# A change to a kernel

A Trainium2 kernel in raw Bass. Each change is traced through the code before it is run; then its result is given, and at the end why.

## The inputs

From the reference program:

~~~python
D_MODEL = 1024
BATCH = 1
SEQ = 512
DEPTH = 1
DEC_BATCH = 8
DEC_SEQ = 4
PAST_LEN = 4096
PAGE_SIZE = 128
H_RET = 4
DK_RET = D_MODEL // H_RET
DV_RET = 2 * DK_RET
D_RET_QK = H_RET * DK_RET
D_RET_V = H_RET * DV_RET
RET_CHUNK = 128
ROPE_BASE = 10000.0
GN_EPS = 1e-5
D_RNN = 1536
RNN_BLOCK = 128
N_RNN_BLOCKS = D_RNN // RNN_BLOCK
CONV_W = 4
LRU_C = 8.0
D_FF = -(-8 * D_MODEL // (3 * 256)) * 256
RMS_EPS = 1e-6
IN_WIDTHS = (D_RET_QK, D_RET_QK, D_RET_V, D_RET_V, D_RNN, D_RNN)
N_IN = sum(IN_WIDTHS)
SPLITS = tuple(int(s) for s in np.cumsum(IN_WIDTHS)[:-1])
kernel_name = "retnet_rglru_parallel_gated_decoder_step"
~~~

The reference program's inputs, by name, type and shape:

~~~text
x_prompt: float32 [1, 512, 1024]
x_sample: float32 [8, 4, 1024]
state_ret: float32 [1, 8, 4, 256, 512]
state_rnn_h: float32 [1, 8, 1536]
state_rnn_conv: float32 [1, 8, 3, 1536]
c_prompt: float32 [1, 1024]
c_sample: float32 [8, 1024]
w_ada: float32 [1, 1024, 6144]
b_ada: float32 [1, 6144]
norm_pre_mix: float32 [1, 1024]
norm_post_mix: float32 [1, 1024]
norm_pre_ffn: float32 [1, 1024]
norm_post_ffn: float32 [1, 1024]
w_in: float32 [1, 1024, 9216]
ret_gn_w: float32 [1, 2048]
w_br_ret: float32 [1, 2048, 1024]
conv_w: float32 [1, 4, 1536]
conv_b: float32 [1, 1536]
w_rg_a: float32 [1, 12, 128, 128]
b_rg_a: float32 [1, 1536]
w_rg_x: float32 [1, 12, 128, 128]
b_rg_x: float32 [1, 1536]
lru_param: float32 [1, 1536]
w_br_rnn: float32 [1, 1536, 1024]
w_mgate: float32 [1, 1024, 2048]
b_mgate: float32 [1, 2048]
w_out: float32 [1, 1024, 1024]
w_ffn_in: float32 [1, 1024, 5632]
w_ffn_out: float32 [1, 2816, 1024]
~~~

## The kernel

This version passes the check below. Parts that the changes do not touch are left out, as marked.

~~~python
from contextlib import ExitStack
import math
import numpy as np
import concourse.bass as bass
from concourse import mybir
ALU = mybir.AluOpType
ACT = mybir.ActivationFunctionType
F32 = mybir.dt.float32
F32R = mybir.dt.float32r
P = 128
D = 1024
KD = D // P
SEQ = 512
NB = 8
TS = 4
NS = NB * TS
T = SEQ + NS
HALF = T // 2
NSEQ = 1 + NB
# ... lines 20 to 25 left out
FF = 2816
NF = FF // P
JT = SEQ // P
ET = DV // P
# ... lines 30 to 40 left out
CON = {}
# ... lines 42 to 47 left out
RAW = 2
# ... lines 49 to 51 left out
RING = 3
AHEAD = 2
COLS = 1024
# ... lines 55 to 57 left out
ADA_COLS = COLS // GROUPS
ROWS = 32
def gamma(h):
    return float(np.float32(1.0) - np.float32(2.0) ** np.float32(-5.0 - h))
class Plan:
    def __init__(self):
        self.slabs = []
        self.slab = {}
        self.tile = {}
        self.place = []
        self.kinds = {}
        self.ringed = []
        self.half_tile = {}
        self.steps = 0
        self.slab_end = {}
        self.tile_end = {}
        self.bank = {}
# ... lines 75 to 80 stand in the diff
        mine = self.kinds.setdefault(kind, [])
        self.place.append((kind, len(mine)))
        mine.append(len(self.slabs))
        if kind != "early":
            self.ringed.append(len(self.slabs))
        self.slabs.append((key, cols))
    def step(self, slab_key, tile_key=None):
        self.steps += 1
        if slab_key is not None:
            self.slab_end[self.slab[slab_key]] = self.steps
# ... lines 91 to 97 left out
        for side, key in enumerate(keys):
            self.half_tile[key] = (pair, side)
    def whole(self, key, parts, kt):
        self.add_tile(key)
        for i in range(parts):
            self.add_slab((*key, "w", i), kt[i] * P)
            self.step((*key, "w", i), key)
    def use_bank(self, key, b):
        self.bank[key] = (b, self.uses[b])
        self.uses[b] += 1
    def use_pair(self, key, p):
        self.pair[key] = (p, self.pair_uses[p])
        self.pair_uses[p] += 1
LAST_PARTS = (slice(0, 352), slice(352, T))
# ... lines 112 to 117 stand in the diff
    if h:
        after[("v", 0)].append("mean")
        after[("v", 2)].append("var")
        after.update({("br", 1): ["p0"], ("br", 3): ["sc", "b0"], ("br", 5): ["b1", "p1"], ("br", 7): ["o01", "b2"],
                      ("g", 0): ["b3", "o23", "p2"], ("g", 1): ["fs", "b4"], ("g", 2): ["b5", "p3"],
                      ("g", 3): ["b6", "os", "b7"]})
    else:
        after.update({("g", 0): ["p0", "sc", "b0"], ("g", 1): ["o01", "b1", "p1", "o2", "b2"],
# ... lines 126 to 135 left out
def later_slabs(m, part):
    first = 4 * m + 2 * part
# ... lines 138 to 148 left out
def make_plan():
    pl = Plan()
    ring = [0]
    def bank(key):
        pl.use_bank(key, 4 + ring[0] % 3)
        ring[0] += 1
    def block(b):
# ... lines 156 to 163 left out
        for half in range(2):
            bank(("mu", h, half))
    def var(h):
        for half in range(2):
# ... lines 168 to 212 left out
    for h in range(H):
        after = retention_units(h)
# ... lines 215 to 241 left out
    for name, m, half in held:
        pl.step((name, m, "w", 0), (name, m, half))
    for key in (("post", 0), ("pre2", 0), ("post", 1), ("pre2", 1)):
        bank(key)
    for half in range(2):
        for n in range(EARLY):
# ... lines 248 to 256 stand in the diff
    pl.add_tile(last)
    for i, n in enumerate(FO_PARTS):
        pl.add_slab((*last, "w", i), n * P)
    pl.step(None, (*last, 0))
    for i in range(len(FO_PARTS)):
        pl.step((*last, "w", i), (*last, 1))
    for half in range(2):
        bank(("post2", half))
    return pl
def slab_source(w, key):
# ... lines 267 to 284 left out
    return w["w_fo"][key[1], :, off:off + FO_PARTS[key[3]] * P]
def hybrid_layer_kernel(nc, w, out):
    pl = make_plan()
    def val(table, key):
        at, n = table[key]
        return slice(at, at + n)
    with ExitStack() as top:
        def sem(name):
            return top.enter_context(nc.semaphore(name))
# ... lines 294 to 299 stand in the diff
        w_hi = sb(top, "w_hi", [P, RING, COLS], F32R)
        w_lo = sb(top, "w_lo", [P, RING, COLS], F32R)
        vec = sb(top, "vec", [P, NVEC])
        con = sb(top, "con", [P, NCON])
        mod = sb(top, "mod", [P, 48, NSEQ])
# ... lines 305 to 371 left out
        turning = ExitStack()
        v3 = sb(turning, "v3", [P, ET, 3 * NS])
        k3 = sb(turning, "k3", [P, 2, 3 * NS])
        turning.close()
        f_out = pm[:, 0:2 * DV].rearrange("p (d e) -> p d e", d=2)
# ... lines 377 to 386 stand in the diff
        early_hi = sb(early, "early_hi", [P, 2 * EARLY, COLS], F32R)
        early_raw0 = sb(early, "early_raw0", [P, 4, COLS])
        sb(early, "first_a_lo", [P, (NF + EARLY) * T - EARLY * T - (2 * EARLY + 4) * COLS])
# ... lines 390 to 395 stand in the diff
        ffn.close()
        vec_in, con_in, rg_in = sem("vec_in"), sem("con_in"), sem("rg_in")
        x_loaded = [sem(f"x_loaded{i}") for i in range(4)]
        ada_in = [sem(f"ada_in{i}") for i in range(FIRST_BLOCKS * KD)]
        late_in = [sem(f"late_in{i}") for i in range(ADA_RING)]
        raw_in = [sem(f"raw_in{i}") for i in range(RAW)]
        early_in = [sem(f"early_in{i}") for i in range(2 * EARLY)]
        cosin_in, dec_in, xres_in = sem("cosin_in"), sem("dec_in"), sem("xres_in")
# ... lines 404 to 407 left out
        hi_ready, lo_ready = sem("hi_ready"), sem("lo_ready")
        multiplied = sem("multiplied")
        taken = [sem(f"taken{i}") for i in range(2)]
        bank_full = {b: sem(f"bank_full{b}") for b in (4, 5, 6, 7)}
        bank_free = {b: sem(f"bank_free{b}") for b in (4, 5, 6, 7)}
# ... lines 413 to 422 left out
        mo_ready, half_gated = sem("mo_ready"), sem("half_gated")
        xsq_ready, h_scaled = sem("xsq_ready"), sem("h_scaled")
        modulated, h_hi_ready, h_ready = sem("modulated"), sem("h_hi_ready"), sem("h_ready")
# ... lines 426 to 430 left out
        scanned, last_saved, y_ready = sem("scanned"), sem("last_saved"), sem("y_ready")
        q_ready, k_ready, qc_ready = sem("q_ready"), sem("k_ready"), sem("qc_ready")
        k3_ready, v3_ready = sem("k3_ready"), sem("v3_ready")
        vst_ready, kst_ready = sem("vst_ready"), sem("kst_ready")
# ... lines 435 to 440 stand in the diff
        def ccol(name, i=0, n=None, rows=P):
            a, k = CON[name]
            n = k if n is None else n
            return con[0:rows, a + i:a + i + n]
        def halves(ap):
            return ap.rearrange("p (a c) -> p a c", a=2)
        def out_tile(key):
            p = pl.tile[key] % 2
            return ps[:, 2 * p:2 * p + 2, 0:HALF]
        def out_part(part):
            n = LAST_PARTS[part].stop - LAST_PARTS[part].start
            return ps[:, 2 * (pl.tile[("fo", KD - 1)] % 2) + part, 0:n]
        def out_half(key):
            pair, side = pl.half_tile[key]
# ... lines 455 to 460 stand in the diff
            return slice(half * HALF, HALF if half == 0 else SEQ)
        def parts_of(i):
            kind, n = pl.place[i]
            if kind == "early":
                return early_hi[:, n, :], early_lo[:, n, :], None
            r = pl.ringed.index(i)
            return w_hi[:, r % RING, :], w_lo[:, r % RING, :], pl.ringed[r - RING] if r >= RING else None
        def samples(ap):
            return ap[:, SEQ:T].rearrange("p (b t) -> p b t", t=TS)
        def wait_tile(eng, key):
            eng.wait_ge(multiplied, pl.tile_end[key])
        def took(key):
            return taken[pl.tile[key] % 2], pl.tile[key] // 2 + 1
        def wait_took(eng, key):
            eng.wait_ge(*took(key))
# ... lines 476 to 506 left out
        def scores(j):
            at = sum(SEQ - i * P for i in range(j))
# ... lines 509 to 524 left out
        block = top.enter_context(nc.Block())
        @block.sync
        def _(sp):
            nxt = [0]
            late = [0]
            def load_late(n):
                while late[0] < n:
# ... lines 532 to 534 left out
                    if j >= ADA_RING:
                        sp.wait_ge(late_used, j - ADA_RING + 1)
# ... lines 537 to 539 left out
            def load_to(s):
                while nxt[0] <= s and nxt[0] < len(pl.slabs):
                    i = nxt[0]
                    key, cols = pl.slabs[i]
                    place, loaded, _, last = raw_slab(i)
                    if last is not None:
                        sp.wait_ge(lo_ready, last + 1)
                    sp.dma_start(place[:, 0:cols], slab_source(w, key)).then_inc(loaded, 16)
                    nxt[0] += 1
            def load_x(i):
                sp.dma_start(x_in[:, 2 * i:2 * i + 2, :], w["x"][:, 2 * i:2 * i + 2, :]).then_inc(x_loaded[i], 16)
            sp.dma_start(con[:], w["con"]).then_inc(con_in, 16)
            load_x(0)
            sp.dma_start(vec[:], w["vec"]).then_inc(vec_in, 16)
            for i in range(1, 4):
                load_x(i)
            for n in range(FIRST_BLOCKS * KD):
                if n == KD:
                    load_to(pl.slab[("gr", 0, "w", 0)])
                sp.dma_start(ada_raw[:, n, :], w["w_ada"][n // KD, n % KD]).then_inc(ada_in[n], 16)
            load_to(pl.slab[("gr", 1, "w", 0)])
            sp.wait_ge(h_ready, KD)
            sp.wait_ge(c4_ready, 1)
            sp.dma_start(rg_w[:], w["w_rg"]).then_inc(rg_in, 16)
            def recurrences_done():
                sp.wait_ge(last_saved, NR)
                sp.wait_ge(tails_saved, NR)
                sp.wait_ge(y_ready, NR)
# ... lines 568 to 574 left out
            sp.dma_start(out["rnn"], rnn_out[:]).then_inc(stored, 16)
            load_to(pl.slab[("v", 0, 1, "w", 0)])
            rnn_memory_free(sp)
            sp.dma_start(cosin[:], w["cosin"]).then_inc(cosin_in, 16)
            for h in range(H):
                load_to(pl.slab[("k", h, 0, "w", 0)])
                if h:
                    wait_freed(sp, ("sc", h - 1, JT - 1))
                sp.dma_start(dec[:], w["dec"][h]).then_inc(dec_in, 16)
            load_to(pl.slab[("wo", KD - 2 * EARLY, "w", 0)])
# ... lines 585 to 590 stand in the diff
                for k in range(KD):
                    sp.wait_ge(y_done, KD * half + k + 1)
                    sp.dma_start(out["y"][:, k, cols], xr_[:, k, cols]).then_inc(stored, 16)
            sp.wait_ge(stored, 16 * (1 + 2 * KD))
        @block.tensor
        def _(pe):
# ... lines 597 to 600 left out
            def three_passes(dst, s, wcol, x_hi, x_lo, first, last):
                hi, lo, _ = parts_of(s)
                whi, wlo = hi[:, wcol:wcol + P], lo[:, wcol:wcol + P]
                for j, (a, b) in enumerate(((whi, x_hi), (whi, x_lo), (wlo, x_hi))):
                    for half in range(2):
                        mm = nc.tensor.matmul(dst[:, half, :], a, b[:, half * HALF:(half + 1) * HALF],
                                              start=first and j == 0, stop=last and j == 2)
                return mm
            def part_passes(dst, s, wcol, x_hi, x_lo, cols, first, last):
                hi, lo, _ = parts_of(s)
                whi, wlo = hi[:, wcol:wcol + P], lo[:, wcol:wcol + P]
# ... lines 612 to 619 stand in the diff
                    pe.wait_ge(lo_ready, s + 1)
# ... lines 621 to 626 stand in the diff
                    mm.then_inc(multiplied, 1)
                    if before_last is not None and i == len(parts) - 1:
                        before_last()
                    if after is not None:
                        after[i]()
            def take_bank(key):
                b, u = pl.bank[key]
                if u:
                    pe.wait_ge(bank_free[b], u)
# ... lines 636 to 641 left out
            def modulation(bank, k, slab, last):
                for g in range(GROUPS):
                    mm = nc.tensor.matmul(ps[g * ROWS:(g + 1) * ROWS, bank, 0:ADA_COLS], c_rows[:, k, :],
                                          slab[:, g * ADA_COLS:(g + 1) * ADA_COLS], start=k == 0, stop=k == KD - 1,
                                          skip_group_check=True)
# ... lines 647 to 680 left out
            def first_tiles(name, ks):
                key = (name, 0)
                s = pl.slab[(*key, "w", 0)]
                if ks[0] == 0:
                    claim(key)
                    pe.wait_ge(lo_ready, s + 1)
                for k in ks:
                    pe.wait_ge(h_ready, k + 1)
                    mm = three_passes(out_tile(key), s, k * P, h_hi[:, k, :], h_lo[:, k, :], k == 0, k == KD - 1)
                if ks[-1] == KD - 1:
                    mm.then_inc(multiplied, 1)
# ... lines 692 to 728 left out
            for m in range(KD):
# ... lines 730 to 737 left out
                project(("bn", m), BN_PARTS, y_hi, y_lo, y_ready if m == 0 else None, 0,
                        after=[lambda: modulate(0), lambda: modulate(1)],
                        before_last=(lambda b=b: turn_later(b)) if m and m % 2 == 0 else None)
            turn_later(ADA_BLOCKS - 1)
            def branch(h, m):
# ... lines 743 to 745 left out
                pe.wait_ge(lo_ready, s + 1)
# ... lines 747 to 751 left out
                mm.then_inc(multiplied, 1)
            def total(keys, src, ready, value):
                pe.wait_ge(ready, value)
# ... lines 755 to 798 left out
            def outputs(h, tiles):
# ... lines 800 to 803 left out
                for o in tiles:
                    dst, full = take_bank(("o", h, o))
                    for j in range(JT):
                        mm = nc.tensor.matmul(dst[:, j * P:SEQ], v_tok[:, j, o * P:(o + 1) * P],
                                              scores(j), start=j == 0, stop=j == JT - 1,
                                              skip_group_check=True)
# ... lines 810 to 819 left out
            def cross(h, pair):
# ... lines 821 to 827 left out
                for b in (2 * pair, 2 * pair + 1):
                    u = h * NB + b
                    for d in range(2):
                        g = 2 * (b % 2) + d
                        nc.tensor.matmul(ps[g * NS:(g + 1) * NS, 7, :], q_st[:, d, NS * b:NS * (b + 1)],
                                         state[:, u % STATES, d, :], start=pair == 0, stop=pair == NB // 2 - 1 and g > 0,
                                         skip_group_check=True)
# ... lines 835 to 846 left out
            def within_samples(h):
                wait_freed(pe, ("scs", h))
                wait_freed(pe, ("tvs", h))
                nc.tensor.matmul(ps[0:NS, 7, :], pms[:, :], v_raw[0:NS, :], start=False, stop=True,
                                 skip_group_check=True).then_inc(bank_full[7], 1)
# ... lines 852 to 881 left out
            for h in range(H):
                after = retention_units(h)
# ... lines 884 to 900 left out
            def claim_half(key):
                pair, side = pl.half_tile[key]
                if side == 0:
                    claim(pair)
                pe.wait_ge(lo_ready, pl.slab[(key[0], key[1], "w", 0)] + 1)
# ... lines 906 to 908 left out
            for i, key in enumerate(held_halves()):
# ... lines 910 to 914 left out
                mm.then_inc(multiplied, 1)
            add_squares(0, range(KD))
            total_part(("post", 1), cols_of(1), 2)
            for half in range(2):
                for n in range(EARLY):
# ... lines 920 to 922 left out
                    for k in range(KD):
                        if (half, n, k) == (0, EARLY - 1, 0):
                            add_squares(1, range(0, KD - 2))
                        if (half, n, k) == (0, EARLY - 1, 3):
                            add_squares(1, range(KD - 2, KD))
                        if n == 0:
                            pe.wait_ge(h_ready, KD * (1 + half) + k + 1)
                        for key in both:
# ... lines 931 to 942 stand in the diff
                k = 0
                for i, n in enumerate(FO_PARTS):
                    s = pl.slab[(*last, "w", i)]
                    pe.wait_ge(lo_ready, s + 1)
                    for j in range(n):
                        mm = part_passes(out_part(half), s, j * P, a_hi[:, k, :], a_lo[:, k, :], LAST_PARTS[half], k == 0,
                                         k == NF - 1)
                        k += 1
                    if half or i == len(FO_PARTS) - 1:
                        mm.then_inc(multiplied, 1)
# ... lines 953 to 956 left out
        def _(act):
# ... lines 958 to 961 left out
            def split_to(s):
                while nxt[0] <= s and nxt[0] < len(pl.slabs):
                    i = nxt[0]
                    cols = pl.slabs[i][1]
                    src, loaded, value, _ = raw_slab(i)
                    act.wait_ge(loaded, value)
# ... lines 968 to 973 stand in the diff
                split_to(pl.slab[(*key, "w", part)] + AHEAD)
            def evacuate(key, dst, func=ACT.Copy, **kw):
                wait_tile(act, key)
                do(A(halves(dst), out_tile(key), func, **kw), *took(key), wait=False)
            def hi_of_first(part):
                act.wait_ge(samples_ready, part + 1)
                for k in range(part * KD // 2, (part + 1) * KD // 2):
# ... lines 981 to 985 left out
                    do(A(h_hi[:, k, :], x_in[:, k, :], ACT.Copy), h_hi_ready, wait=False)
# ... lines 987 to 1008 left out
            for b in range(FIRST_BLOCKS):
                act.wait_ge(block_done, KD * (b + 1))
                do(A(ada_row0[:, b, :], ps[:, (2, 7)[b], 0:ADA_COLS], ACT.Copy), row_ready, wait=False)
# ... lines 1012 to 1033 left out
            def modulation_rows(b):
# ... lines 1035 to 1037 left out
                do(A(ada_row[:, :], ps[:, 4, 0:ADA_COLS], ACT.Copy), *pair_freed(("ad", b)), wait=False)
            act.wait_ge(h_ready, KD)
            for n in range(NR):
# ... lines 1041 to 1050 left out
                do(A(xp[:, n % 2, 3:3 + HALF], t[:, 0, :], ACT.Copy), wait=False)
                do(A(xp[:, n % 2, 3 + HALF:3 + SEQ], t[:, 1, 0:SEQ - HALF], ACT.Copy), wait=False)
                do(A(xs[:, n % 2, :, 3:3 + TS], t[:, 1, SEQ - HALF:HALF].rearrange("p (b t) -> p b t", t=TS),
                     ACT.Copy), *took(("xr", n)), wait=False)
# ... lines 1055 to 1079 left out
            def turned(key, dst, src, **kw):
                wait_full(act, key)
                do(A(dst, src, ACT.Copy, **kw), *freed(key), wait=False)
# ... lines 1083 to 1138 left out
            for h in range(H):
                after = retention_units(h)
# ... lines 1141 to 1160 left out
            for m in range(KD):
                split_to(pl.slab[("br", H - 1, m // 2, "w")] + AHEAD)
                act.wait_ge(mixed, m + 1)
                do(A(h_hi[:, m, :], acc[:, m, :], ACT.Copy), mix_hi_ready, wait=False)
            def gated(name, m, gate, added):
# ... lines 1166 to 1169 left out
                do(A(halves(sqn[:, m % 2, :]), t, ACT.Square), sq_ready, wait=False)
                do(A(mo[:, m, 0:HALF], t[:, 0, :], ACT.Copy, scale=gate[:, m, 0:1]), wait=False)
                do(A(mo[:, m, HALF:SEQ], t[:, 1, 0:SEQ - HALF], ACT.Copy, scale=gate[:, m, 0:1]), wait=False)
                do(A(mo[:, m, SEQ:T], t[:, 1, SEQ - HALF:HALF], ACT.Copy), *took((name, m)), wait=False)
            def gated_half(name, m, half, t, gate, added, read):
                wait_tile(act, (name, m, half))
                act.wait_ge(sq_added, added)
                do(A(sqn[:, m % 2, cols_of(half)], t, ACT.Square), sq_ready, wait=False)
                if half == 0:
                    do(A(mo[:, m, 0:HALF], t, ACT.Copy, scale=gate[:, m, 0:1]), *read, wait=False)
                    return
                do(A(mo[:, m, HALF:SEQ], t[:, 0:SEQ - HALF], ACT.Copy, scale=gate[:, m, 0:1]), wait=False)
                do(A(mo[:, m, SEQ:T], t[:, SEQ - HALF:HALF], ACT.Copy), *read, wait=False)
            def held_tile(m, half):
                key = ("wo", m, half)
                pair, side = pl.half_tile[key]
                read = took(pair) if side else (mo_ready, 1) if (m, half) == (KD - 1, 0) else (None, None)
# ... lines 1187 to 1189 left out
            def square_of_sum(half, k):
                act.wait_ge(x1_ready, KD * half + k + 1)
                do(A(x1_sq[:, k, :], xr_[:, k, cols_of(half)], ACT.Square), xsq_ready, wait=False)
            def hi_of_second(half, k):
# ... lines 1194 to 1199 stand in the diff
                    act.wait_ge(a_ready, EARLY * half + n - 1)
                do(A(a_tmp[:, n % 2, cols_of(half)], out_half(("fg", n, half)), ACT.Silu), half_gated, wait=False)
            act.wait_ge(mix_ready, KD)
            states_stored(act)
            for m in range(KD - len(HELD)):
                split_to(pl.slab[("wo", m + 2, "w", 0)])
                gated("wo", m, gate1, max(m - 2, 1) if m >= 2 else 0)
            split_to(pl.slab[("wo", KD - 1, "w", 0)])
            for m in HELD:
                held_tile(m, 0)
            std(("post",), 0, rsn, D, eps_rms)
            split_to(pl.slab[("fu", EARLY - 1, "w", 0)])
            x1 = iter(range(KD))
            for m, n in zip(HELD, (2, 3, 3)):
                held_tile(m, 1)
                for _ in range(n):
                    square_of_sum(0, next(x1))
            std(("pre2",), 0, rsn, D, eps_rms)
            std(("post",), 1, rsn, D, eps_rms)
# ... lines 1219 to 1224 stand in the diff
            silu_half(1, 0)
            for k in range(KD):
                hi_of_second(1, k)
            silu_half(2, 0)
# ... lines 1229 to 1239 stand in the diff
            ahead(("fo", KD - 1), 2)
            last = KD - 1
            for part, cols in enumerate(LAST_PARTS):
                t, end = out_part(part), min(cols.stop, SEQ)
                wait_tile(act, ("fo", last, part))
                act.wait_ge(sq_added, KD + KD - 3)
                do(A(sqn[:, last % 2, cols], t, ACT.Square), sq_ready, wait=False)
                do(A(mo[:, last, cols.start:end], t[:, 0:end - cols.start], ACT.Copy, scale=gate2[:, last, 0:1]),
                   *((None, None) if part else (mo_ready, 2)), wait=False)
# ... lines 1249 to 1253 left out
        def _(dve):
# ... lines 1255 to 1258 left out
            def split_to(s):
                while nxt[0] <= s and nxt[0] < len(pl.slabs):
                    i = nxt[0]
                    cols = pl.slabs[i][1]
                    dve.wait_ge(hi_ready, i + 1)
                    hi, lo, _ = parts_of(i)
                    V.tensor_tensor(lo[:, 0:cols], raw_slab(i)[0][:, 0:cols], hi[:, 0:cols].bitcast(F32),
                                    ALU.subtract).then_inc(lo_ready, 1)
                    nxt[0] += 1
            def ahead(key, part=0):
                split_to(pl.slab[(*key, "w", part)] + AHEAD)
# ... lines 1270 to 1276 left out
            def lo_of_input(first, x, k):
                dve.wait_ge(h_hi_ready, first + k + 1)
# ... lines 1279 to 1294 left out
            def add_bias(tile, src, g, n):
                per = ADA_COLS // P
                bias = vcol("b_ada", tile, per * n).rearrange("p (g j) -> p g j", j=per)
                parts = src[:, 0:ADA_COLS].rearrange("p (j g c) -> p g j c", j=per, c=ROWS)
# ... lines 1299 to 1304 left out
            def first_input(part):
                ks = slice(part * KD // 2, (part + 1) * KD // 2)
                dve.wait_ge(turned0, part + 1)
# ... lines 1308 to 1392 left out
            def rope(name, h, i):
# ... lines 1394 to 1400 left out
                else:
                    do(V.tensor_tensor(halves(rot[:, 0, :]), x, sin, ALU.mult), wait=False)
                    do(V.tensor_tensor(halves(rot[:, 1, :]), x, cos, ALU.mult), *took((name, h, 1)))
                    do(V.tensor_tensor(dst[:, 0, :], dst[:, 0, :], rot[:, 0, :], ALU.subtract), wait=False)
# ... lines 1405 to 1419 left out
            def add_tiles(h):
                wait_full(dve, ("os", h))
                parts = ps[:, pl.bank[("os", h)][0], :].rearrange("p (e g c) -> p e c g", e=ET, c=NS)
# ... lines 1423 to 1455 left out
            def mix_last(m):
# ... lines 1457 to 1461 left out
                do(V.tensor_tensor(acc[:, m, :], acc[:, m, :], ga, ALU.add), mixed, wait=False)
# ... lines 1463 to 1500 left out
            for h in range(H):
                after = retention_units(h)
# ... lines 1503 to 1547 left out
            def add_to_norm(ready, m, cols, signal):
                dve.wait_ge(sq_ready, KD + ready)
# ... lines 1550 to 1560 left out
            def add_normed(half, k, signal):
                y, x, r = (t[:, prompt_of(half)] for t in (mo[:, k, :], xr_[:, k, :], rsn))
                do(V.tensor_tensor(y, y, r, ALU.mult))
                do(V.tensor_tensor(x, x, y, ALU.add), signal, wait=False)
# ... lines 1565 to 1569 left out
            def second_input(half):
                at = prompt_of(half)
# ... lines 1572 to 1579 left out
            def product_half(n, half):
                key = ("fu", n, half)
                t = a_tmp[:, n % 2, cols_of(half)]
                dve.wait_ge(half_gated, EARLY * half + n + 1)
# ... lines 1584 to 1594 left out
            dve.wait_ge(xres_in, 16)
# ... lines 1596 to 1613 left out
            hs2 = mo[:, :, SEQ:T]
            do(V.tensor_tensor(hs2, xr_[:, :, SEQ:T], rsn[:, SEQ:T].unsqueeze(1).to_broadcast([P, KD, NS]), ALU.mult))
            do(V.tensor_tensor(all_samples(mo), all_samples(mo), for_samples(scale2), ALU.mult))
            do(V.tensor_tensor(all_samples(mo), all_samples(mo), for_samples(mod[:, 3 * KD:4 * KD, :]), ALU.add))
            do(V.tensor_copy(h_hi[:, :, SEQ:T], hs2))
            do(V.tensor_tensor(h_lo[:, :, SEQ:T], hs2, h_hi[:, :, SEQ:T].bitcast(F32), ALU.subtract))
            second_input(1)
            product_half(2, 0)
# ... lines 1622 to 1635 stand in the diff
                if m:
                    add_to_norm(first + m + 1, m, whole, sq_added)
            ahead(("fo", KD - 1), 2)
            def add_last(part, k):
                at = slice(LAST_PARTS[part].start, min(LAST_PARTS[part].stop, SEQ))
                y, x, r = mo[:, k, at], xr_[:, k, at], rsn[:, at]
                do(V.tensor_tensor(y, y, r, ALU.mult))
                do(V.tensor_tensor(x, x, y, ALU.add), y_done, wait=False)
            def one_over_last(part):
                wait_freed(dve, ("post2", part))
                r = rsn[:, LAST_PARTS[part]]
                do(V.reciprocal(r, r))
# ... lines 1648 to 1653 stand in the diff
                    add_to_norm(first + KD + 1, KD - 1, LAST_PARTS[1], norm_summed)
            wait_took(dve, ("fo", KD - 1))
            one_over_last(1)
            samples_normed(gate2)
            for k in range(KD):
                add_last(1, k)
        @block.gpsimd
        def _(pool):
# ... lines 1662 to 1677 left out
            pool.wait_ge(h_ready, KD)
# ... lines 1679 to 1716 left out
            for h in range(H):
# ... lines 1718 to 1729 left out
                for b in range(NB):
# ... lines 1731 to 1737 left out
                    lo = slice(2 * NS, 3 * NS)
                    do(G.tensor_tensor(k_st[lo, u % 2, :], k_msk[lo, :], k_st[lo, u % 2, :].bitcast(F32),
                                       ALU.subtract), kst_ready)
                    if STATES <= u + 2 < H * NB:
                        last = u + 2 - STATES
                        pool.wait_ge(s_stored[last % STATES], 16 * (last // STATES + 1))
                        load_state(u + 2)
                    if u:
# ... lines 1746 to 1751 stand in the diff
        at, n = CON[name]
        con[0:rows, at:at + n] = np.asarray(a, np.float64).reshape(rows, n)
    lg = [math.log(gamma(h)) for h in range(H)]
    put("ident", P, np.eye(P))
# ... lines 1756 to 1773 left out
    kk, mm = w.shape
    return w.reshape(kk // P, P, mm // P, P).transpose(2, 1, 0, 3).reshape(mm // P, P, kk)
def kernel(**inputs):
# ... lines 1777 to 1779 left out
    at = {}
# ... lines 1781 to 1785 left out
    parts = {
# ... lines 1787 to 1810 left out
    at["w_fin"] = np.stack([weight_tiles(x["w_ffn_in"][0][:, :FF]), weight_tiles(x["w_ffn_in"][0][:, FF:])], axis=1)
# ... lines 1812 to 1835 left out
~~~

## The check

Each version is built for the chip and then run in the instruction-level simulator with its race detector on. The run must end, and the outputs must be finite and agree with the reference within bounds. A version can fail by a data race, a semaphore race, a deadlock, NaN or inf, wrong values, a read of memory that it has not written, or a refusal by the build. The simulator fills memory that was never written with NaN and refuses most reads of bytes that still belong to an earlier tile.

## Change 1, to the kernel above

~~~diff
--- before.py
+++ after.py
@@ -75,6 +75,7 @@
         self.uses = [0] * 8
         self.pair = {}
         self.pair_uses = [0] * 4
+        self.banks_before = []
     def add_slab(self, key, cols):
         self.slab[key] = len(self.slabs)
         kind = "early" if key[0] in ("fg", "fu") and key[1] < EARLY else "raw"
@@ -112,6 +113,10 @@
 HELD = tuple(range(KD - RING, KD))
 EARLY = 3
 FO_PARTS = (8, 7, 7)
+FIRST = 6
+PAIRS = NF - FIRST
+PRODUCTS = 7
+BLOCK = KD // 2 * P
 def retention_units(h):
     after = {("v", 0): [], ("v", 1): ["tv0"], ("v", 2): ["tv1"], ("v", 3): ["tv2"], ("k", 0): ["tv3", "tvs"],
              ("q", 0): ["tk"]}
@@ -248,9 +253,10 @@
             pl.add_halves([("fg", n, half), ("fu", n, half)])
             for name in ("fg", "fu"):
                 pl.step((name, n, "w", 0), (name, n, half))
-    for n in range(EARLY, NF):
+    for n in range(EARLY, FIRST):
         pl.whole(("fg", n), 1, [KD])
         pl.whole(("fu", n), 1, [KD])
+    pl.banks_before = list(pl.uses)
     for m in range(KD - 1):
         pl.whole(("fo", m), 3, FO_PARTS)
     last = ("fo", KD - 1)
@@ -294,6 +300,9 @@
         def sb(ctx, name, shape, dt=F32):
             return ctx.enter_context(nc.sbuf_tensor(name, shape, dt))
         ps = top.enter_context(nc.psum_tensor("ps", [P, 8, 512], F32))
+        h_scope = ExitStack()
+        h_mem = sb(h_scope, "h_mem", [P, 2, KD, T])
+        h_scope.close()
         h_hi = sb(top, "h_hi", [P, KD, T], F32R)
         h_lo = sb(top, "h_lo", [P, KD, T], F32R)
         raw = sb(top, "raw", [P, RAW, COLS])
@@ -377,10 +386,15 @@
         ret.close()
         gbr_scope.close()
         ffn = ExitStack()
-        mo = sb(ffn, "mo", [P, KD, T])
-        xr_ = sb(ffn, "x_res", [P, KD, T])
-        sqn = sb(ffn, "sqn", [P, 2, T])
-        rsn = sb(ffn, "rsn", [P, T])
+        norm = ExitStack()
+        mo = sb(norm, "mo", [P, KD, T])
+        xr_ = sb(norm, "x_res", [P, KD, T])
+        sqn = sb(norm, "sqn", [P, 2, T])
+        rsn = sb(norm, "rsn", [P, T])
+        norm.close()
+        x_lo = sb(ffn, "x_lo", [P, KD, T], F32R)
+        x_hi = sb(ffn, "x_hi", [P, KD, T], F32R)
+        s13_raw = sb(ffn, "s13_raw", [P, 2, 2, BLOCK])
         a_tmp = sb(ffn, "a_tmp", [P, 2, T])
         early = ExitStack()
         sb(early, "first_a_hi", [P, EARLY * T])
@@ -390,6 +404,11 @@
         early_lo = sb(early, "early_lo", [P, 2 * EARLY, COLS], F32R)
         early_raw1 = sb(early, "early_raw1", [P, 2, COLS])
         early.close()
+        a_scope = ExitStack()
+        a_mem = sb(a_scope, "a_mem", [P, 2, NF, T])
+        a_scope.close()
+        s24_raw = a_mem[:, :, NF - 1, 0:BLOCK]
+        a22_raw = a_mem[:, 1, NF - 2, 0:BLOCK]
         x1_sq = early_raw0[:, 0:3, :].rearrange("p s c -> p (s c)")[:, 0:KD * HALF].rearrange("p (k t) -> p k t", k=KD)
         a_hi = sb(ffn, "a_hi", [P, NF, T], F32R)
         a_lo = sb(ffn, "a_lo", [P, NF, T], F32R)
@@ -435,6 +454,17 @@
         r_ready = sem("r_ready")
         mixed, mix_hi_ready, mix_ready, x1_ready = (sem(n) for n in ("mixed", "mix_hi_ready", "mix_ready", "x1_ready"))
         a_ready, y_done = sem("a_ready"), sem("y_done")
+        a11_in = [sem(f"a11_in{i}") for i in range(2)]
+        s1_in = [sem(f"s1_in{i}") for i in range(2)]
+        s3_in = [sem(f"s3_in{i}") for i in range(2)]
+        s1_added = [sem(f"s1_added{i}") for i in range(2)]
+        s3_added = [sem(f"s3_added{i}") for i in range(2)]
+        a22_in = sem("a22_in")
+        x1_stored, h_kept, x_summed, x_hi_ready, x_ready = (sem(n) for n in ("x1_stored", "h_kept", "x_summed",
+                                                                            "x_hi_ready", "x_ready"))
+        sums_ready, blocks_hi, blocks_ready = sem("sums_ready"), sem("blocks_hi"), sem("blocks_ready")
+        product_done, part_copied, row_made, pair_gated, banks_read, a_hi_ready = (sem(n) for n in (
+            "product_done", "part_copied", "row_made", "pair_gated", "banks_read", "a_hi_ready"))
         def vcol(name, i, n=1):
             a = VEC[name][0] + i
             return vec[:, a:a + n]
@@ -455,6 +485,43 @@
             return ps[:, 2 * (pl.tile[pair] % 2) + side, 0:HALF]
         def took_half(key):
             return took(pl.half_tile[key][0])
+        last_plain = pl.slab[("fu", FIRST - 1, "w", 0)]
+        def place_of(slab):
+            return (pl.ringed.index(last_plain) + slab - 1) % RING
+        def blocks_to(w, h, slab):
+            if slab == 3:
+                return h[:, 0:2, HALF:HALF + BLOCK // 2]
+            return w[:, place_of(slab), :].rearrange("p (b c) -> p b c", b=2)
+        def blocks_from(p, slab):
+            if slab == 3:
+                return a22_raw.rearrange("p (b c) -> p b c", b=2)
+            if slab == 2:
+                return s24_raw
+            if slab == 1:
+                return s13_raw[:, p % 2, :, :]
+            return raw[:, p % 2, :].rearrange("p (b c) -> p b c", b=2)
+        def block_columns(w, h, name, k):
+            if name == "A22":
+                at = HALF + k % 2 * P
+                return h[:, k // 2, at:at + P]
+            slab, side = {"A11": (0, 0), "A12": (0, 1), "S1": (1, 0), "S3": (1, 1), "S2": (2, 0), "S4": (2, 1)}[name]
+            at = side * BLOCK + k * P
+            return w[:, place_of(slab), at:at + P]
+        def x_block(h, x, name):
+            src, part, half = {"B11": (h, 0, 0), "B21": (h, 1, 0), "B22": (h, 1, 1), "XC": (x, 0, 0), "XB": (x, 0, 1),
+                               "XA": (x, 1, 1), "XD": (x, 1, 0)}[name]
+            return src[:, part * KD // 2:(part + 1) * KD // 2, half * HALF:(half + 1) * HALF]
+        def copied(i):
+            return h_mem[:, i // 2, 2 + i % 2, HALF:T]
+        def product_banks(p):
+            if p % 2:
+                return 4, 5, 6
+            first, second = (2 * (pl.tile[(name, FIRST - 1)] % 2) for name in ("fg", "fu"))
+            return first, first + 1, second
+        def products_until(p, n):
+            return PRODUCTS * p + n
+        def a_count(n):
+            return 2 * EARLY + max(n - EARLY + 1, 0)
         def cols_of(half):
             return slice(half * HALF, (half + 1) * HALF)
         def prompt_of(half):
@@ -585,6 +652,36 @@
             sp.wait_ge(mix_ready, KD)
             states_stored(sp)
             sp.dma_start(xr_[:], w["x"]).then_inc(xres_in, 16)
+            load_to(pl.slab[("fu", EARLY, "w", 0)])
+            sp.wait_ge(x1_ready, 2 * KD)
+            sp.dma_start(out["y"], xr_[:]).then_inc(x1_stored, 16)
+            load_to(last_plain)
+            def load_blocks(p):
+                n, u = FIRST + p, p % 2
+                if p < 2:
+                    of_slot = [i for i in pl.kinds["raw"] if i <= last_plain and pl.place[i][1] % RAW == u]
+                    sp.wait_ge(lo_ready, of_slot[-1] + 1)
+                else:
+                    sp.wait_ge(blocks_ready, 4 * (p - 2) + 1)
+                sp.dma_start(raw[:, u, :], w["w_fin"][n, 0]).then_inc(a11_in[u], 16)
+                if p < 2:
+                    sp.wait_ge(h_ready, 3 * KD)
+                else:
+                    sp.wait_ge(blocks_ready, 4 * (p - 2) + 2)
+                sp.dma_start(s13_raw[:, u, 0, :], w["w_fin"][n, 1][:, 0:BLOCK]).then_inc(s1_in[u], 16)
+                sp.dma_start(s13_raw[:, u, 1, :], w["w_fin"][n, 1][:, 0:BLOCK]).then_inc(s3_in[u], 16)
+                if p:
+                    sp.wait_ge(blocks_ready, 4 * (p - 1) + 4)
+                sp.dma_start(a22_raw, w["w_fin"][n, 1][:, BLOCK:2 * BLOCK]).then_inc(a22_in, 16)
+            for p in range(PAIRS):
+                load_blocks(p)
+            for i in range(RAW):
+                of_set = [p for p in range(PAIRS) if p % 2 == pl.place[last_plain + 1 + i][1] % RAW]
+                sp.wait_ge(blocks_ready, 4 * of_set[-1] + 1)
+                load_to(last_plain + 1 + i)
+            sp.wait_ge(product_done, products_until(PAIRS, 0))
+            sp.wait_ge(x1_stored, 16)
+            sp.dma_start(xr_[:], out["y"]).then_inc(xres_in, 16)
             load_to(len(pl.slabs) - 1)
             for half in range(2):
                 cols = LAST_PARTS[half]
@@ -612,8 +709,10 @@
                 for j, (a, b) in enumerate(((whi, x_hi), (whi, x_lo), (wlo, x_hi))):
                     mm = nc.tensor.matmul(dst, a, b[:, cols], start=first and j == 0, stop=last and j == 2)
                 return mm
-            def project(key, parts, hi, lo, ready=None, base=0, after=None, before_last=None):
+            def project(key, parts, hi, lo, ready=None, base=0, after=None, before_last=None, each=None):
                 claim(key)
+                if key == ("fo", 0):
+                    pe.wait_ge(banks_read, PAIRS - 1)
                 k, total = 0, sum(parts)
                 for i, n in enumerate(parts):
                     s = pl.slab[(*key, "w", i)]
@@ -621,6 +720,8 @@
                     for j in range(n):
                         if ready is not None:
                             pe.wait_ge(ready, base + k + 1)
+                        if each is not None:
+                            each(k)
                         mm = three_passes(out_tile(key), s, j * P, hi[:, k, :], lo[:, k, :],
                                           k == 0, k == total - 1)
                         k += 1
@@ -931,12 +1032,49 @@
                             mm = half_step(key, k)
                             if k == KD - 1:
                                 mm.then_inc(multiplied, 1)
-            for n in range(EARLY, NF):
+            for n in range(EARLY, FIRST):
                 project(("fg", n), [KD], h_hi, h_lo)
                 project(("fu", n), [KD], h_hi, h_lo)
-            pe.wait_ge(a_ready, 2 * EARLY + NF - EARLY)
+            def product(bank, block, name, add=False):
+                for k in range(KD // 2):
+                    whi, wlo = (block_columns(w, h, block, k) for w, h in ((w_hi, h_hi), (w_lo, h_lo)))
+                    xh, xl = x_block(h_hi, x_hi, name)[:, k, :], x_block(h_lo, x_lo, name)[:, k, :]
+                    for j, (a, b) in enumerate(((whi, xh), (whi, xl), (wlo, xh))):
+                        mm = nc.tensor.matmul(ps[:, bank, 0:HALF], a, b, start=not add and k == 0 and j == 0,
+                                              stop=k == KD // 2 - 1 and j == 2, skip_group_check=True)
+                mm.then_inc(product_done, 1)
+            for p in range(PAIRS):
+                q, s, t = product_banks(p)
+                if p == 0:
+                    wait_took(pe, ("fg", FIRST - 1))
+                if p == 1:
+                    for b in (q, s, t):
+                        pe.wait_ge(bank_free[b], pl.banks_before[b])
+                if p >= 2:
+                    pe.wait_ge(banks_read, p - 1)
+                pe.wait_ge(blocks_ready, 4 * p + 1)
+                product(q, "A11", "B11")
+                if p == 0:
+                    wait_took(pe, ("fu", FIRST - 1))
+                    pe.wait_ge(x_ready, 1)
+                pe.wait_ge(blocks_ready, 4 * p + 2)
+                product(t, "S1", "XC")
+                if p == 0:
+                    pe.wait_ge(x_ready, 4)
+                pe.wait_ge(blocks_ready, 4 * p + 3)
+                pe.wait_ge(part_copied, 4 * p + 1)
+                product(q, "S2", "XA", add=True)
+                product(s, "A12", "B21")
+                pe.wait_ge(part_copied, 4 * p + 3)
+                product(q, "S3", "XB", add=True)
+                product(t, "S4", "B22", add=True)
+                pe.wait_ge(blocks_ready, 4 * p + 4)
+                pe.wait_ge(part_copied, 4 * p + 4)
+                product(q, "A22", "XD", add=True)
+            def a_there(k):
+                pe.wait_ge(a_ready, a_count(k))
             for m in range(KD - 1):
-                project(("fo", m), FO_PARTS, a_hi, a_lo)
+                project(("fo", m), FO_PARTS, a_hi, a_lo, each=a_there if m == 0 else None)
             last = ("fo", KD - 1)
             claim(last)
             for half in range(2):
@@ -968,6 +1106,8 @@
                     hi, _, last = parts_of(i)
                     if last is not None:
                         act.wait_ge(multiplied, pl.slab_end[last])
+                    if last_plain < i <= last_plain + RING:
+                        act.wait_ge(product_done, products_until(PAIRS - 1, 4 + i - last_plain - 1))
                     A(hi[:, 0:cols], src[:, 0:cols], ACT.Copy).then_inc(hi_ready, 1)
                     nxt[0] += 1
             def ahead(key, part=0):
@@ -1194,6 +1334,11 @@
                 act.wait_ge(h_scaled, KD * half + k + 1)
                 do(A(h_hi[:, k, prompt_of(half)], mo[:, k, prompt_of(half)], ACT.Identity, bias=mod[:, 3 * KD + k, 0:1]),
                    h_hi_ready, wait=False)
+            def keep(half):
+                at = prompt_of(half)
+                for k in range(KD):
+                    act.wait_ge(h_ready, KD * (1 + half) + k + 1)
+                    do(A(mo[:, k, at], mo[:, k, at], ACT.Identity, bias=mod[:, 3 * KD + k, 0:1]), h_kept, wait=False)
             def silu_half(n, half):
                 wait_tile(act, ("fg", n, half))
                 if n >= 2:
@@ -1219,6 +1364,7 @@
             for k in range(KD):
                 hi_of_second(0, k)
             silu_half(0, 0)
+            keep(0)
             for k in range(KD):
                 square_of_sum(1, k)
             std(("pre2",), 1, rsn, D, eps_rms)
@@ -1229,11 +1375,71 @@
             ahead(("fg", EARLY))
             for n in range(EARLY):
                 silu_half(n, 1)
-            for n in range(EARLY, NF):
-                ahead(("fg", n))
+            keep(1)
+            def plain_ahead(key):
+                split_to(min(pl.slab[(*key, "w", 0)] + AHEAD, last_plain))
+            def hi_of_blocks(p, slab):
+                if p == PAIRS:
+                    split_to(last_plain + 1 + slab)
+                    return
+                u, loaded = p % 2, 16 * (p // 2 + 1)
+                if slab == 0:
+                    act.wait_ge(a11_in[u], loaded)
+                elif slab == 1:
+                    act.wait_ge(s1_added[u], loaded)
+                    act.wait_ge(s3_added[u], loaded)
+                elif slab == 2:
+                    act.wait_ge(sums_ready, p + 1)
+                else:
+                    act.wait_ge(a22_in, 16 * (p + 1))
+                if p:
+                    act.wait_ge(product_done, products_until(p - 1, 4 + slab))
+                else:
+                    act.wait_ge(multiplied, pl.tile_end[(("fu", FIRST - 2), ("fg", FIRST - 1), ("fu", FIRST - 1),
+                                                         ("fu", FIRST - 1))[slab]])
+                do(A(blocks_to(w_hi, h_hi, slab), blocks_from(p, slab), ACT.Copy), blocks_hi, wait=False)
+            def copy_part(p, i, product):
+                act.wait_ge(product_done, products_until(p, product))
+                if p:
+                    act.wait_ge(row_made, 3 * (p - 1) + (1, 2, 3, 2)[i])
+                q, _, t = product_banks(p)
+                do(A(copied(i), ps[:, t if i == 1 else q, 0:HALF], ACT.Copy), part_copied, wait=False)
+            def gate_pair(p):
+                act.wait_ge(row_made, 3 * p + 3)
+                do(A(a_tmp[:, 0, :], a_tmp[:, 0, :], ACT.Silu), half_gated, wait=False)
+            def hi_of_gated(p):
+                act.wait_ge(pair_gated, p + 1)
+                do(A(a_hi[:, FIRST + p, :], a_tmp[:, 0, :], ACT.Copy), a_hi_ready, wait=False)
+            for n in range(EARLY, FIRST):
+                plain_ahead(("fg", n))
+                if n == EARLY:
+                    act.wait_ge(x1_stored, 16)
+                    for i, name in enumerate(("XC", "XB", "XA", "XD")):
+                        act.wait_ge(x_summed, i + 1)
+                        do(A(x_block(None, x_hi, name), x_block(None, mo, name), ACT.Copy), x_hi_ready, wait=False)
                 act.wait_ge(a_ready, EARLY + n - 1 if n >= EARLY + 2 else n + 2)
                 evacuate(("fg", n), a_tmp[:, n % 2, :], ACT.Silu)
-                ahead(("fu", n))
+                plain_ahead(("fu", n))
+                if n == FIRST - 1:
+                    hi_of_blocks(0, 0)
+                    hi_of_blocks(0, 1)
+            for p in range(PAIRS):
+                if p < 1:
+                    hi_of_blocks(p, 2)
+                if p:
+                    gate_pair(p - 1)
+                hi_of_blocks(p, 3)
+                copy_part(p, 0, 1)
+                if p:
+                    hi_of_gated(p - 1)
+                copy_part(p, 1, 2)
+                copy_part(p, 2, 3)
+                hi_of_blocks(p + 1, 0)
+                copy_part(p, 3, 5)
+                hi_of_blocks(p + 1, 1)
+                hi_of_blocks(p + 1, 2)
+            gate_pair(PAIRS - 1)
+            hi_of_gated(PAIRS - 1)
             for m in range(KD - 1):
                 ahead(("fo", m), 2)
                 gated("fo", m, gate2, KD + max(m - 2, 1) if m >= 2 else 0)
@@ -1622,14 +1828,89 @@
             ahead(("fg", EARLY))
             for n in range(EARLY):
                 product_half(n, 1)
-            for n in range(EARLY, NF):
-                ahead(("fg", n))
-                ahead(("fu", n))
+            def plain_ahead(key):
+                split_to(min(pl.slab[(*key, "w", 0)] + AHEAD, last_plain))
+            def sums_of_input():
+                dve.wait_ge(h_kept, 2 * KD)
+                b11, b12 = (x_block(None, mo, name) for name in ("XC", "XB"))
+                b21, b22 = (x_block(None, mo, name) for name in ("XD", "XA"))
+                do(V.tensor_tensor(b11, b11, b12, ALU.subtract), x_summed)
+                do(V.tensor_tensor(b12, b22, b12, ALU.subtract), x_summed)
+                do(V.scalar_tensor_tensor(b22, b11, -1.0, b22, ALU.mult, ALU.subtract), x_summed)
+                do(V.scalar_tensor_tensor(b21, b22, -1.0, b21, ALU.mult, ALU.subtract), x_summed)
+                for i, name in enumerate(("XC", "XB", "XA", "XD")):
+                    dve.wait_ge(x_hi_ready, i + 1)
+                    do(V.tensor_tensor(x_block(None, x_lo, name), x_block(None, mo, name),
+                                       x_block(None, x_hi, name).bitcast(F32), ALU.subtract), x_ready)
+            def sums_of_weights(p):
+                u, loaded = p % 2, 16 * (p // 2 + 1)
+                a11, a12 = raw[:, u, 0:BLOCK], raw[:, u, BLOCK:2 * BLOCK]
+                s2, s4 = s24_raw[:, 0, :], s24_raw[:, 1, :]
+                dve.wait_ge(a11_in[u], loaded)
+                dve.wait_ge(s1_added[u], loaded)
+                do(V.tensor_tensor(s2, s13_raw[:, u, 0, :], a11, ALU.add))
+                do(V.tensor_tensor(s4, s2, a12, ALU.add), sums_ready)
+            def lo_of_blocks(p, slab):
+                if p == PAIRS:
+                    split_to(last_plain + 1 + slab)
+                    return
+                dve.wait_ge(blocks_hi, 4 * p + slab + 1)
+                do(V.tensor_tensor(blocks_to(w_lo, h_lo, slab), blocks_from(p, slab),
+                                   blocks_to(w_hi, h_hi, slab).bitcast(F32), ALU.subtract), blocks_ready)
+            gate, up = a_tmp[:, 0, :], a_tmp[:, 1, :]
+            def first_row(p, half):
+                _, s, t = product_banks(p)
+                dve.wait_ge(part_copied, 4 * p + (1, 3)[half])
+                dve.wait_ge(product_done, products_until(p, (4, 6)[half]))
+                do(V.tensor_tensor(gate[:, cols_of(half)], copied((0, 2)[half]), ps[:, (s, t)[half], 0:HALF], ALU.add),
+                   row_made)
+            def second_row(p):
+                dve.wait_ge(part_copied, 4 * p + 4)
+                do(V.tensor_tensor(up[:, cols_of(1)], copied(3), copied(1), ALU.add), row_made)
+            def gated_pair(p):
+                dve.wait_ge(half_gated, 2 * EARLY + p + 1)
+                dve.wait_ge(product_done, products_until(p, 7))
+                for half in range(2):
+                    g = gate[:, cols_of(half)]
+                    u = up[:, cols_of(1)] if half else ps[:, product_banks(p)[0], 0:HALF]
+                    do(V.scalar_tensor_tensor(g, u, -1.0, g, ALU.mult, ALU.mult), pair_gated if half else banks_read)
+            def lo_of_gated(p):
+                dve.wait_ge(a_hi_ready, p + 1)
+                do(V.tensor_tensor(a_lo[:, FIRST + p, :], gate, a_hi[:, FIRST + p, :].bitcast(F32), ALU.subtract), a_ready)
+            def plain_gated(n):
                 t = a_tmp[:, n % 2, :]
                 wait_took(dve, ("fg", n))
                 wait_tile(dve, ("fu", n))
                 do(V.tensor_tensor(halves(t), halves(t), out_tile(("fu", n)), ALU.mult), *took(("fu", n)))
                 split_x(a_hi[:, n, :], a_lo[:, n, :], t, a_ready)
+            for n in range(EARLY, FIRST):
+                plain_ahead(("fg", n))
+                if n == EARLY:
+                    sums_of_input()
+                plain_ahead(("fu", n))
+                if n < FIRST - 1:
+                    plain_gated(n)
+            sums_of_weights(0)
+            lo_of_blocks(0, 0)
+            lo_of_blocks(0, 1)
+            for p in range(PAIRS):
+                lo_of_blocks(p, 2)
+                if p:
+                    gated_pair(p - 1)
+                else:
+                    plain_gated(FIRST - 1)
+                lo_of_blocks(p, 3)
+                if p:
+                    lo_of_gated(p - 1)
+                if p + 1 < PAIRS:
+                    sums_of_weights(p + 1)
+                first_row(p, 0)
+                lo_of_blocks(p + 1, 0)
+                second_row(p)
+                lo_of_blocks(p + 1, 1)
+                first_row(p, 1)
+            gated_pair(PAIRS - 1)
+            lo_of_gated(PAIRS - 1)
             first = len(items)
             for m in range(KD - 1):
                 ahead(("fo", m), 2)
@@ -1648,6 +1929,7 @@
             add_to_norm(first + KD, KD - 1, LAST_PARTS[0], norm_summed)
             dve.wait_ge(mo_ready, 2)
             one_over_last(0)
+            dve.wait_ge(xres_in, 32)
             for k in range(KD):
                 add_last(0, k)
                 if k == KD // 2 - 1:
@@ -1746,6 +2028,14 @@
                         store_state(u - 1)
             store_state(H * NB - 1)
             states_stored(pool)
+            for p in range(PAIRS):
+                n, u = FIRST + p, p % 2
+                pool.wait_ge(s1_in[u], 16 * (p // 2 + 1))
+                pool.dma_start(s13_raw[:, u, 0, :], w["w_fin"][n, 1][:, BLOCK:2 * BLOCK], accum_op=ALU.add)\
+                    .then_inc(s1_added[u], 16)
+                pool.wait_ge(s3_in[u], 16 * (p // 2 + 1))
+                pool.dma_start(s13_raw[:, u, 1, :], w["w_fin"][n, 0][:, 0:BLOCK], accum_op=ALU.add)\
+                    .then_inc(s3_added[u], 16)
 def constants():
     con = np.zeros((P, NCON), np.float32)
     def put(name, rows, a):
~~~

### Trace

1. The hunks, in order.
- `Plan`: adds `banks_before`.
- Constants: `FIRST = 6`, `PAIRS = 16`, `PRODUCTS = 7`, `BLOCK = 512`.
- `make_plan`: plain gate/up slabs now only for n = 3..5; records bank uses.
- `h_mem`: a view laid where `h_hi`, `h_lo` follow.
- SBUF: `x_lo`, `x_hi`, `s13_raw` over `mo`, `x_res`, `sqn`, `rsn`; `a_mem` over `a_hi`, `a_lo`.
- Semaphores for loads, sums, blocks, products, copies and rows.
- Helpers: `place_of`, `blocks_to`, `blocks_from`, `x_block`, `copied`, `product_banks`.
- SP: spills `xr_` to `out["y"]`, loads blocks, reloads `xr_`.
- PE: `project` gains waits; seven products per pair.
- ACT: `split_to` gains a wait; `keep`, `hi_of_blocks`, copies, gating.
- DVE: sums, low parts, rows, gating; a second `xres_in` wait.
- Pool: accumulating DMAs into `s13_raw`.

2. Algebra. `S1` = A21+A22, `S3` = A21+A11, `S2 = S1+A11`, `S4 = S2+A12`. This is Winograd's form with the up row negated. `XC = B11-B12`, `XB = B22-B12`, `XA = -XC-B22`, `XD = -XA-B21`. The left half of the up row comes out as bank q's A11·B11 + S2·XA + S3·XB + A22·XD, which is minus the up product there. The `-1.0` in `gated_pair` restores the sign. The values close.

3. Views of h. Slab 3 goes to `h[:, 0:2, HALF:HALF + BLOCK // 2]`, columns 272..528 of k = 0, 1: that is B12, which no product reads. `copied(i)` lies in k = 2, 3 of the same quadrant. Slab 3 at p = 0 waits for `("fu", FIRST - 1)`, and the first copy waits for product 1, behind all the plain tiles on PE. Closed.

4. Views of a. `s24_raw` is row 21 of both halves, `a22_raw` row 20 of the low half. Early storage in floats: `early_hi` 1632..7776, `early_raw0` ..11872, low padding ..13600, `early_lo` ..19744, `early_raw1` ..21792. Row 21 of `a_hi` starts at 11424, touching only slab 3 of `early_raw0`, whose splits precede this on DVE. `a_lo[20]` starts at 22848, past all of it. At p = 15 `lo_of_blocks(15, 3)` reads `a22_raw` before `lo_of_gated(14)` writes row 20. Closed.

5. x buffers. ACT waits `x1_stored` ≥ 16 before writing `x_hi` over `x_res`. `x_lo` is computed over `mo` in place, element for element, after `x_hi_ready`. SP reloads `xr_` only after `product_done` ≥ 112, and DVE waits `xres_in` ≥ 32. The new floats after the x buffers are 2048 against 1632, a growth of 1664 bytes per partition; the full SBUF sum cannot be formed, since allocations are left out.

6. Product order, from the PE loop: A11 (1), S1 (2), S2 (3), A12 (4), S3 (5), S4 (6), A22 (7). Thus slab 0 is free after product 4, slab 1 after 5, slab 2 after 6, slab 3 after 7. The wait `products_until(p - 1, 4 + slab)` matches this from p = 1 onward. The steady ring is sound, provided each slab keeps its own slot.

7. Which slots are these at the two ends? Let R be `pl.ringed.index(last_plain)`, the index of fu5. The plan adds fg3, fu3, fg4, fu4, fg5, fu5 with one slab each, so fu4 is R-2, fg5 is R-1, fu5 is R. `parts_of` uses `r % RING` with `RING = 3`. `place_of(slab)` returns `(R + slab - 1) % 3`: slab 0 sits in fg5's slot, slab 1 in fu5's slot, slab 2 in R+1 ≡ R-2, fu4's slot.

8. The waits at p = 0 are `(("fu", FIRST - 2), ("fg", FIRST - 1), ("fu", FIRST - 1), ...)[slab]`: slab 0 waits for fu4, slab 1 for fg5, slab 2 for fu5. Each wait names the tile one slot earlier than the one overwritten. Does another wait cover the difference?
- Slab 0 into fg5's slot: ACT has run `evacuate(("fg", 5), ...)`, whose `wait_tile` needs fg5 multiplied. Covered by program order.
- Slab 1 into fu5's slot: ACT waits `s1_added`, `s3_added` and fg5's `multiplied`. `s1_added` goes back to SP's `lo_ready` for raw slots and `h_ready` ≥ 24; neither follows fu5's matmuls. Before it ACT did only `plain_ahead(("fu", 5))`, which waits at most for loads and older slots, and `hi_of_blocks(0, 0)`, which waits for fu4 and `a11_in[0]`. Nothing waits for fu5's `multiplied`.

9. Who reads that slot then? PE runs `project(("fu", 5), [KD], h_hi, h_lo)` directly after fg5, with 8 × 3 × 2 = 48 matmuls reading `w_hi` and `w_lo` at slot R % 3. Once fg5 has incremented `multiplied`, ACT may write `w_hi[:, R % 3, :]` while PE still reads it. TensorE and ScalarE run independently, with only semaphores between them, as the Trainium skill's architecture page says. The DVE write `lo_of_blocks(0, 1)` into `w_lo` follows only `blocks_hi` ≥ 2. It also comes before `plain_gated(5)`, where DVE would first wait for fu5's tile. So both weight halves are exposed.

10. Could PE be held so that fu5 necessarily finishes first? PE's fu5 needs `lo_ready` for its slab and the claim of its banks; these come from work before or beside ACT's writes, and give no edge from fu5's last matmul to ACT. The pair is unordered.

11. The other end repeats it. Slab `last_plain + 1` (the first of fo 0) has r = R+1, which is slab 2's slot with S2 and S4. `split_to` waits `products_until(PAIRS - 1, 4 + 0)`, 109, whereas S4 of pair 15 is product 111. Slab `last_plain + 2` goes to slab 0's slot with a wait of 110, enough; `last_plain + 3` goes to slab 1's slot with 111, enough. The first can overwrite S4's weights before PE reads them.

12. Other places. Every later partial product into bank q waits on the `part_copied` of the preceding sum: 4p+1, 4p+3, 4p+4. Odd pairs use banks 4, 5, 6 after `banks_before` frees. `a_count(21)` = 6 + 19 = 25, matching 6 + 3 + 16 increments of `a_ready`. For p ≥ 2, SP reloads `raw` after `blocks_ready` ≥ 4(p-2)+1. Does that cover `sums_of_weights(p - 2)`, which also reads `raw`? DVE runs it before `lo_of_blocks(p - 2, 0)`, so yes. No wait cycle shows in p = 0 or p = 1: ACT's trailing `hi_of_blocks(p + 1, 2)` needs `sums_ready`, which DVE gives before its `first_row(p, 0)`.

13. Weighing. The slot mapping in `place_of` disagrees with every boundary wait. The first consequence is at p = 0: slab 1's high and low writes into fu5's slot against fu5's matmuls, with no order between them. The second is the first fo slab against S4 of pair 15. The forecast is a data race in SBUF, reported at fu5's weight slot before any wrong values are compared.

Verdict before the run: it fails with a data race (chance of passing: 3 in 100).

### Result

The version failed with a data race.

~~~text
RaceCondition: Single-core race (core 0)
WRITE(w_hi) without proper synchronization with prior op READ(w_hi) which is DVE instruction #851, but this WRITE is only synchronized with DVE instructions through #850.
Prior Instruction I-15116 : DVE TensorTensor wait:S[hi_ready]>=140 out=[dt.float32r@w_lo_set+1024:[[3072, 128], [1, 1024]]] in=[dt.float32@raw_set+1024:[[2048, 128], [1, 1024]], dt.float32@w_hi_set+1024:[[3072, 128], [1, 1024]]] op=AluOpType.subtract  update:S[lo_ready]++1
Current Instruction I-12640 : ACT Activation wait:S[multiplied]>=164 out=[dt.float32r@w_hi_set+1024:[[3072, 128], [1, 1024]]] in=[dt.float32@s13_raw_set:[[2048, 128], [1, 1024]], 0, 1, 0] func=ActivationFunctionType.Copy  update:S[blocks_hi]++1
~~~

## Trying a fix

Step 8 of the trace found this: `w_hi_set+1024` is fu5's slot, `multiplied` >= 164 is fg5's end, and the ACT write from `s13_raw_set` is slab 1 of pair 0. The prior reader, DVE #851, is fu5's low split (`hi_ready` >= 140), a second victim beside step 9's matmuls.

~~~diff
--- before.py
+++ after.py
@@ -488,5 +488,5 @@
         last_plain = pl.slab[("fu", FIRST - 1, "w", 0)]
         def place_of(slab):
-            return (pl.ringed.index(last_plain) + slab - 1) % RING
+            return (pl.ringed.index(last_plain) + slab + 1) % RING
         def blocks_to(w, h, slab):
             if slab == 3:
~~~

Slabs 0, 1 and 2 now take the slots of fu4, fg5 and fu5, exactly the tiles that pair 0 waits for, and each tile's end implies its low split. At the other end, products 109, 110 and 111 free the slots in the order of the three fo slabs. No semaphore, count or buffer size changes. What remains is a fault elsewhere that this race hid, chiefly in left-out lines or the SBUF overlays. Chance of passing: 86 in 100.

The patched version passed the check.

The run bears out the one-line patch: with the slots moved, the check passes and no second fault shows. It does not test the hand-over to the first fo slab alone, and the patched version was not run on a chip. The patch cures the fault, gives up no overlap and no part of the change, and mends both ends of the ring. That 164 is fg5's end and 140 is fu5's slab rests on left-out counts.

## Why change 1 failed

The deciding rule is that engines run independently and only semaphores order them, as the Trainium skill's architecture page says. A slot may be rewritten by another engine only when the write is ordered after its last readers, by its own wait or through earlier ones.

Before the change every ring slab took its slot from `parts_of`, which also returns the slab `RING` places earlier, and `split_to` waited for that slab's `slab_end` on `multiplied`. Slot and wait came from one index.

A chip would be exposed too: PE's fu5 matmuls follow fg5 and read the slot that ACT may then write (not run).

The trace in hindsight. The forecast was right. Steps 7 and 8 decided it, and both hold: the slot arithmetic and the missing order for slab 1. Step 9 is incomplete: it named only PE's fu5 matmuls as readers exposed to the `w_hi` write, while the message names a DVE low split reading `w_hi` in the same slot. The same missing order leaves both open.

Step 11's second fault, the first fo slab waiting for 109 while S4 is product 111, was never reached by a run of the failing version. The patched version does not have it: that slab now takes slab 0's slot, last used by product 109. Step 5's space sum rested on left-out lines; the build got past it.

To carry over. When new data takes over slots of an existing ring, write out which tile last held each slot and check that the hand-over wait, or an earlier wait that the writer has already passed, covers that tile's last readers. Count as readers both the matmuls and the split that reads the high half.
